# A change to a kernel

A Trainium2 kernel in Tile. Each change is traced through the code before it is run; then its result is given, and at the end why.

## The inputs

From the reference program:

~~~python
D_MODEL = 1024
BATCH = 1
SEQ = 512
DEPTH = 1
D_MIX = D_MODEL
D_A = D_MIX // 2
D_B = D_MIX - D_A
HEAD_DIM = 64
H_A = D_A // HEAD_DIM
H_B = D_B // HEAD_DIM
N_KV = 2
GQA = H_B // N_KV
D_KV = N_KV * HEAD_DIM
CHUNK = 128
CMP_BLOCK = 32
CMP_STRIDE = 16
CMP_HIDDEN = 256
SEL_BLOCK = 64
N_SELECT = 16
WINDOW = 512
Q_BLOCK = 128
N_GATES = 3
D_IN = 2 * D_A + D_B + 6 * D_KV + N_GATES * H_B
D_FF = int(math.ceil(8 * D_MODEL / 3 / 256)) * 256
EPS = 1e-6
NEG = -1e30
FORCE = 1e4
kernel_name = "hybrid_gmlp_nsa_parallel_heads"
_first_inputs = setup_inputs
_narrow_inputs = setup_inputs
~~~

The reference program's inputs, by name, type and shape:

~~~text
x: float32 [1, 512, 1024]
norm_mix_w: float32 [1, 1024]
w_in: float32 [1, 1024, 2328]
gmlp_norm_w: float32 [1, 512]
gmlp_ws: float32 [1, 8, 128, 128]
gmlp_bs: float32 [1, 8, 128]
cmp_pos_k: float32 [1, 32, 64]
cmp_pos_v: float32 [1, 32, 64]
cmp_k_w1: float32 [1, 2048, 256]
cmp_k_w2: float32 [1, 256, 64]
cmp_v_w1: float32 [1, 2048, 256]
cmp_v_w2: float32 [1, 256, 64]
gate_b: float32 [1, 24]
out_norm_a_w: float32 [1, 512]
out_norm_b_w: float32 [1, 512]
w_o: float32 [1, 1024, 1024]
norm_ffn_w: float32 [1, 1024]
w_gate: float32 [1, 1024, 2816]
w_up: float32 [1, 1024, 2816]
w_down: float32 [1, 2816, 1024]
final_norm_w: float32 [1024]
~~~

## The kernel

This version passes the check below. Lines that stand in the diff are not repeated here, as marked.

~~~python
from contextlib import ExitStack
import concourse.bass as bass
import concourse.tile as tile
from concourse import mybir
from concourse.masks import make_identity
from concourse._compat import with_exitstack
F32 = mybir.dt.float32
F32R = mybir.dt.float32r
AF = mybir.ActivationFunctionType
OP = mybir.AluOpType
AX = mybir.AxisListType
PSUM = bass.MemoryType.PSUM
EPS = 1e-6
NEG = -8e30
BIG = 3e38
P = 128
S = 512
NT = S // P
DM = 1024
KD = DM // P
DA = 512
HD = 64
NH = 8
NKV = 2
NCMP = 31
DFF = 2816
NFB = DFF // P
# ... lines 28 to 33 stand in the diff
    tc: tile.TileContext,
    x, norm_mix_w, w_in, gmlp_norm_w, gmlp_ws, gmlp_bs,
    cmp_pos_k, cmp_pos_v, cmp_k_w1, cmp_k_w2, cmp_v_w1, cmp_v_w2,
    gate_b, out_norm_a_w, out_norm_b_w, w_o, norm_ffn_w,
    w_gate, w_up, w_down, final_norm_w,
    out,
):
    nc = tc.nc
# ... lines 42 to 57 stand in the diff
        nc.vector.tensor_tensor(out=o, in0=a, in1=hi.bitcast(F32), op=OP.subtract)
    def copy_a(o, a):
# ... lines 60 to 77 stand in the diff
        nc.tensor.matmul(ps, lhsT=sl, rhs=mh, start=False, stop=last)
    def bcast_row(vec, n, name, tag=None):
# ... lines 80 to 98 stand in the diff
    nc.vector.memset(ones, 1.0)
    mhalf = cp.tile([P, 1], F32, name="mhalf")
    nc.vector.memset(mhalf, -0.5)
    maskw = cp.tile([P, S], F32, name="maskw")
    nc.gpsimd.memset(maskw, 0.0)
    nc.gpsimd.affine_select(out=maskw[:, S - P:], in_=maskw[:, S - P:], compare_op=OP.is_ge, fill=NEG,
                            base=0, pattern=[[-1, P]], channel_multiplier=1)
    cmask = cp.tile([P, NT, 32], F32, name="cmask")
    nc.gpsimd.memset(cmask, 0.0)
    nc.gpsimd.affine_select(out=cmask, in_=cmask, compare_op=OP.is_ge, fill=NEG,
                            base=-31, pattern=[[P, NT], [-16, 32]], channel_multiplier=1)
    valid = cp.tile([P, 1], F32, name="valid")
    nc.gpsimd.memset(valid, 1.0)
    nc.gpsimd.affine_select(out=valid, in_=valid, compare_op=OP.is_ge, fill=0.0,
                            base=-31, pattern=[[0, 1]], channel_multiplier=1)
# ... lines 114 to 169 stand in the diff
            for par in range(2):
                base = z[rows, par:par + 1]
# ... lines 172 to 230 stand in the diff
                nc.tensor.matmul(kc, lhsT=w2_sb[:, c], rhs=hid[:, c].rearrange("p (h n) -> p h n", h=NKV),
                                 start=(c == 0), stop=(c == 1))
            for par in range(2):
                A = KC[:, :, par, par * HD:par * HD + NCMP]
                B = KC[:, :, par, par * HD + 32:par * HD + 32 + NCMP]
                copy_a(A[0:HD], kc)
                copy_a(B[HD:P], kc)
                sub(A[HD:P], kc, A[0:HD])
                sub(B[0:HD], kc, A[0:HD])
        else:
            vc = cps[:NCMP, :, 0:HD]
            for h in range(NKV):
                for c in range(2):
                    nc.tensor.matmul(vc[:, h], lhsT=hid[:, c, h * NCMP:(h + 1) * NCMP], rhs=w2_sb[:, c],
# ... lines 245 to 250 stand in the diff
    nc.gpsimd.memset(gw.bitcast(F32), 0.0)
# ... lines 252 to 358 stand in the diff
        nc.vector.tensor_reduce(out=mx, in_=s, op=OP.max, axis=AX.X)
        nc.vector.tensor_tensor(out=s, in0=s, in1=mx.unsqueeze(2).to_broadcast([P, NH, 32]), op=OP.subtract)
        nc.scalar.activation(s, s, AF.Exp, scale=0.125)
        sm = small([P, NH], f"smc{i}", "smc")
        nc.vector.tensor_reduce(out=sm, in_=s, op=OP.add, axis=AX.X)
        nc.vector.reciprocal(sm, sm)
        if i == 0:
# ... lines 366 to 414 stand in the diff
                PT = t4([P, 2, S], F32R, f"PT_{name}")
                copy_a(PT[:rows, 0], ptf)
# ... lines 417 to 532 stand in the diff
        "gate_b", "out_norm_a_w", "out_norm_b_w", "w_o", "norm_ffn_w",
        "w_gate", "w_up", "w_down", "final_norm_w"]
_OUTS = [((1, 512, 1024), "float32")]
def kernel(**inputs):
    import numpy as _np
    import concourse.bacc as _bacc
    import concourse.tile as _tile
    from concourse import mybir as _mybir
    from concourse.bass_utils import run_bass_kernel_spmd as _run
    nc = _bacc.Bacc("TRN2", target_bir_lowering=False, num_devices=1)
    arrays, args = {}, []
    for name in _INS:
        a = _np.ascontiguousarray(inputs[name])
        arrays[f"in_{name}_dram"] = a
        args.append(nc.dram_tensor(f"in_{name}_dram", a.shape, _mybir.dt.from_np(a.dtype), kind="ExternalInput").ap())
    for i, (shape, dtype) in enumerate(_OUTS):
        dt = _mybir.dt.from_np(_np.dtype(dtype))
        args.append(nc.dram_tensor(f"out_{i}_dram", shape, dt, kind="ExternalOutput").ap())
    with _tile.TileContext(nc) as tc:
        hybrid_gmlp_nsa_kernel(tc, *args)
    r = _run(nc, [arrays], core_ids=[0])
    return r.results[0]["out_0_dram"]
~~~

## The check

Each version is built for the chip and then run in the instruction-level simulator with its race detector on. The run must end, and the outputs must be finite and agree with the reference within bounds. A version can fail by a data race, a semaphore race, a deadlock, NaN or inf, wrong values, a read of memory that it has not written, or a refusal by the build. The simulator fills memory that was never written with NaN and refuses most reads of bytes that still belong to an earlier tile. Tile gives a tile its slot at its first write; tiles of one tag take their slots in the order in which the code first writes them, while other ready work may be reordered; a deadlock over slots is found when the kernel is built. The race detector takes semaphore waits and drains, with what follows from them, as order. Queue order serves between TensorE's matmuls and transposes, except in the row-tile case below; on another engine it does not order a compute instruction's write after an earlier compute instruction's read, whatever the distance. It also counts as data races, when nothing orders them, two engines on one PSUM bank and 32-partition quadrant, reads included; two matmuls from different row tiles of one tiling mode into one bank and quadrant; and two Pool instructions in which different Q7 cores both read or both write the same 16 partitions, the cores being counted from each operand's start partition. A wait on an engine's compute instruction covers its earlier compute instructions. Most reads of SBUF or PSUM bytes last written under another tensor's name are refused, padding included.

## Change 1, to the kernel above

~~~diff
--- before.py
+++ after.py
@@ -28,6 +28,7 @@
 C_U, C_V, C_Q, C_KC, C_KS, C_KW, C_G = 0, 512, 1024, 1536, 1792, 2048, 2304
 NG = 24
 FFN_GROUPS = (12, 10)
+NBIG, NP, NRAW, NSPL, T4, T2 = 11, 3, 3, 4, 3, 5
 @with_exitstack
 def hybrid_gmlp_nsa_kernel(
     ctx: ExitStack,
@@ -42,16 +43,16 @@
     x, out = x[0], out[0]
     w_in, w_o, w_gate, w_up, w_down = w_in[0], w_o[0], w_gate[0], w_up[0], w_down[0]
     cp = ctx.enter_context(tc.tile_pool(name="consts", bufs=1))
-    bp = ctx.enter_context(tc.tile_pool(name="big", bufs=7))
+    bp = ctx.enter_context(tc.tile_pool(name="big", bufs=NBIG))
     wp = ctx.enter_context(tc.tile_pool(name="weights", bufs=2))
     tp = ctx.enter_context(tc.tile_pool(name="temps", bufs=3))
     sp = ctx.enter_context(tc.tile_pool(name="small", bufs=4))
-    def big(shape, dt, name):
-        return bp.tile(shape, dt, tag="big", name=name)
+    def b8(shape, dt, name):
+        return bp.tile(shape, dt, tag="b8", name=name)
     def t4(shape, dt, name):
-        return tp.tile(shape, dt, tag="t4", name=name, bufs=3)
+        return tp.tile(shape, dt, tag="t4", name=name, bufs=T4)
     def t2(shape, dt, name):
-        return tp.tile(shape, dt, tag="t2", name=name, bufs=4)
+        return tp.tile(shape, dt, tag="t2", name=name, bufs=T2)
     def small(shape, name, tag, bufs=4):
         return sp.tile(shape, F32, name=name, tag=tag, bufs=bufs)
     def sub(o, a, hi):
@@ -60,18 +61,21 @@
         nc.scalar.activation(o, a, AF.Copy)
     def scale_p(o, a, s):
         nc.gpsimd.tensor_scalar(out=o, in0=a, scalar1=s, scalar2=1.0, op0=OP.mult, op1=OP.mult)
-    def load_unit(parts, shape, name):
-        raw = wp.tile([P, *shape], F32, tag="wr", name=f"{name}_r")
-        for dst, src in parts:
-            nc.sync.dma_start(dst(raw), src)
-        hi = wp.tile([P, *shape], F32R, tag="wh", name=f"{name}_h")
-        lo = wp.tile([P, *shape], F32R, tag="wl", name=f"{name}_l")
-        copy_a(hi, raw)
-        sub(lo, raw, hi)
-        return hi, lo
+    def load_raw(src, shape, name):
+        raw = wp.tile([P, *shape], F32, tag="wr", name=f"{name}_r", bufs=NRAW)
+        nc.sync.dma_start(raw, src)
+        return raw
+    def split(raw, shape, name):
+        w = wp.tile([P, 2, *shape], F32R, tag="ws", name=f"{name}_s", bufs=NSPL)
+        copy_a(w[:, 0], raw)
+        sub(w[:, 1], raw, w[:, 0])
+        return w[:, 0], w[:, 1]
     def load_cols(w, r0, nk, c0, n, name):
         src = w[r0:r0 + nk * P, c0:c0 + n].rearrange("(k p) f -> p k f", p=P)
-        return load_unit([(lambda r: r, src)], [nk, n], name)
+        return split(load_raw(src, [nk, n], name), [nk, n], name)
+    def after(later, earlier):
+        tc.add_manual_dep(later.ins, earlier.ins.name,
+                          mybir.DependencyInfo(mybir.DependencyClass.NoSync, mybir.DependencyReason.DATA), reason="order")
     def mm3(ps, sh, sl, mh, ml, first, last):
         nc.tensor.matmul(ps, lhsT=sh, rhs=mh, start=first, stop=False)
         nc.tensor.matmul(ps, lhsT=sh, rhs=ml, start=False, stop=False)
@@ -80,19 +84,24 @@
         t = cp.tile([P, DM if tag else n], F32, name=name, tag=tag or name)[:, :n]
         nc.sync.dma_start(t, bass.AP(tensor=vec.tensor, offset=vec.offset, ap=[[0, P], [1, n]]))
         return t
-    x_sb = big([P, NT, DM], F32, "x_sb")
-    for t in range(NT):
-        nc.sync.dma_start(x_sb[:, t], x[t * P:(t + 1) * P])
+    x_sb = [b8([P, 2, DM], F32, f"x_sb{t}") for t in range(2)]
+    def xt(t):
+        return x_sb[t // 2][:, t % 2]
     wrow = t4([1, DM], F32, "wrow")
     nc.scalar.dma_start(wrow, norm_mix_w)
-    u_kcvc = load_cols(w_in, 0, KD, C_KC, 256, "w_kcvc")
+    wv_raw = []
+    for t in range(NT):
+        nc.sync.dma_start(xt(t), x[t * P:(t + 1) * P])
+        if t < NRAW:
+            wv_raw.append(load_raw(w_in[t * 256:(t + 1) * 256, C_V:C_V + 512].rearrange("(k p) f -> p k f", p=P),
+                                   [2, 512], f"wv{t}"))
     vec = cp.tile([80, P], F32, name="vec")
-    nc.scalar.dma_start(vec[0:4], out_norm_a_w[0].rearrange("(k p) -> k p", p=P))
-    nc.scalar.dma_start(vec[4:8], out_norm_b_w[0].rearrange("(k p) -> k p", p=P))
-    nc.scalar.dma_start(vec[8:16], gmlp_bs[0])
+    nc.gpsimd.dma_start(vec[0:4], out_norm_a_w[0].rearrange("(k p) -> k p", p=P))
+    nc.gpsimd.dma_start(vec[4:8], out_norm_b_w[0].rearrange("(k p) -> k p", p=P))
+    nc.gpsimd.dma_start(vec[8:16], gmlp_bs[0])
     for r0, pos in ((16, cmp_pos_k), (48, cmp_pos_v)):
         for c in range(2):
-            nc.scalar.dma_start(vec[r0:r0 + 32, c * HD:(c + 1) * HD], pos[0])
+            nc.gpsimd.dma_start(vec[r0:r0 + 32, c * HD:(c + 1) * HD], pos[0])
     ident = cp.tile([P, P], F32, name="ident")
     make_identity(nc, ident)
     ones = cp.tile([1, P], F32, name="ones")
@@ -114,56 +123,86 @@
     def rstd_of(ssq, n, name):
         ms = small([P, 1], f"ms_{name}", "ms", 8)
         nc.vector.tensor_scalar(out=ms, in0=ssq, scalar1=1.0 / n, scalar2=EPS, op0=OP.mult, op1=OP.add)
-        r = sp.tile([P, 1], F32, name=f"rstd_{name}", tag="rstd", bufs=8)
+        r = small([P, 1], f"rstd_{name}", "rstd", 8)
         nc.gpsimd.tensor_tensor(out=r, in0=ms, in1=mhalf, op=OP.pow)
         return r
     def square_sum(src, junk, name):
-        acc = sp.tile([P, 1], F32, name=f"ssq_{name}", tag="ssq", bufs=8)
+        acc = small([P, 1], f"ssq_{name}", "ssq", 8)
         nc.scalar.activation(junk, src, AF.Square, accum_out=acc)
         return acc
-    def norm_transpose(pool, tag, bufs, x_t, ssq, wb, dst_h, dst_l, t, name):
+    def norm_transpose(x_t, ssq, wb, xs, dst_h, dst_l, t, name):
         r = rstd_of(ssq, DM, name)
-        xs = t4([P, DM], F32, f"xs_{name}")
         for hf in range(2):
             c = slice(hf * 512, hf * 512 + 512)
-            nc.vector.scalar_tensor_tensor(out=xs[:, c], in0=x_t[:, c], scalar=r, in1=wb[hf],
+            nc.vector.scalar_tensor_tensor(out=xs[:, c], in0=x_t[:, c], scalar=r, in1=wb[:, c],
                                            op0=OP.mult, op1=OP.mult)
-            pt = pool.tile([P, 4, P], F32, tag=tag, name=f"pt_{name}_{hf}", bufs=bufs)
+            pt = bank("T", [P, 4, P], f"pt_{name}_{hf}")
             for k in range(4):
                 nc.tensor.transpose(pt[:, k], xs[:, (hf * 4 + k) * P:(hf * 4 + k + 1) * P], ident)
-            d = (slice(None), slice(hf * 4, hf * 4 + 4), slice(t * P, (t + 1) * P))
-            copy_a(dst_h[d], pt)
-            sub(dst_l[d], pt, dst_h[d])
+            d = (slice(None), slice(None), slice(t * P, (t + 1) * P))
+            copy_a(dst_h[hf][d], pt)
+            sub(dst_l[hf][d], pt, dst_h[hf][d])
     zp = tc.tile_pool(name="ps_z", bufs=1, space=PSUM, reuse_waits="tile")
     ps = zp.__enter__()
-    def bank(tag, bufs, shape, name):
-        return ps.tile(shape, F32, tag=tag, name=name, bufs=bufs)
-    wps = [bank("M", 5, [P, 512], f"wps{h}") for h in range(2)]
+    NB = {"M": 2, "S": 2, "T": 3, "O": 1, "G": 4, "D": 4}
+    def bank(tag, shape, name):
+        return ps.tile(shape, F32, tag=tag, name=name, bufs=NB[tag])
+    wbn = cp.tile([P, DM], F32, name="wbn", tag="wb")
     for h in range(2):
-        nc.tensor.matmul(wps[h], lhsT=ones, rhs=wrow[:, h * 512:h * 512 + 512], start=True, stop=True)
-    hT_h = big([P, KD, S], F32R, "hT_h")
-    hT_l = big([P, KD, S], F32R, "hT_l")
-    for t in range(NT):
-        junk = t4([P, DM], F32, f"junk{t}")
-        ssq = square_sum(x_sb[:, t], junk, f"x{t}")
-        norm_transpose(ps, "T", 3, x_sb[:, t], ssq, wps, hT_h, hT_l, t, f"x{t}")
-    vps = bank("T", 3, [P, 512], "vps")
+        wps = bank("S", [P, 512], f"wps{h}")
+        nc.tensor.matmul(wps, lhsT=ones, rhs=wrow[:, h * 512:h * 512 + 512], start=True, stop=True)
+        copy_a(wbn[:, h * 512:h * 512 + 512], wps)
+    hTh = [b8([P, 4, S], F32R, f"hTh{a}") for a in range(2)]
+    hTl = [b8([P, 4, S], F32R, f"hTl{a}") for a in range(2)]
+    for t in range(NT):
+        xs = t4([P, DM], F32, f"xs{t}")
+        ssq = square_sum(xt(t), xs, f"x{t}")
+        norm_transpose(xt(t), ssq, wbn, xs, hTh, hTl, t, f"x{t}")
+    def tokmajor(c0, name, tags, raws=()):
+        zs = [bank(tags[t], [P, 512], f"z_{name}{t}") for t in range(NT)]
+        units = []
+        for g in range(4):
+            if g < len(raws):
+                units.append(split(raws[g], [2, 512], f"w{name}{g}"))
+            else:
+                units.append(load_cols(w_in, g * 256, 2, c0, 512, f"w{name}{g}"))
+        for t in range(NT):
+            ts = slice(t * P, (t + 1) * P)
+            for g, (hi, lo) in enumerate(units):
+                for k in range(2):
+                    kk = g * 2 + k
+                    mm3(zs[t], hTh[kk // 4][:, kk % 4, ts], hTl[kk // 4][:, kk % 4, ts], hi[:, k], lo[:, k],
+                        kk == 0, kk == KD - 1)
+        return zs
+    vnh = b8([P, NT, DA], F32R, "vnh")
+    vnl = b8([P, NT, DA], F32R, "vnl")
+    zs = tokmajor(C_V, "v", "MMSS", wv_raw)
+    gwb = bcast_row(gmlp_norm_w, DA, "gwb", tag="wb2")
+    for t, z in enumerate(zs):
+        gv = t2([P, DA], F32, f"gv{t}")
+        nc.scalar.activation(gv, z, AF.Gelu_apprx_tanh)
+        vf = t2([P, DA], F32, f"vf{t}")
+        ssq = square_sum(gv, vf, f"v{t}")
+        r = rstd_of(ssq, DA, f"v{t}")
+        nc.vector.scalar_tensor_tensor(out=vf, in0=gv, scalar=r, in1=gwb, op0=OP.mult, op1=OP.mult)
+        copy_a(vnh[:, t], vf)
+        sub(vnl[:, t], vf, vnh[:, t])
+    vps = bank("T", [P, 512], "vps")
     nc.tensor.transpose(vps[:, :80], vec, ident[:80, :80])
     vecT = cp.tile([P, 80], F32, name="vecT")
     copy_a(vecT, vps[:, :80])
     w_a, w_b, bsT = vecT[:, 0:4], vecT[:, 4:8], vecT[:, 8:16]
     pos = {"k": vecT[:, 16:48], "v": vecT[:, 48:80]}
-    def fblock(unit, c0, name):
-        hi, lo = unit
-        z = bank("M", 5, [P, S], f"z_{name}")
+    def fblock(c0, name):
+        hi, lo = load_cols(w_in, 0, KD, c0, P, f"w_{name}")
+        z = bank("M", [P, S], f"z_{name}")
         for k in range(KD):
-            mm3(z, hi[:, k, c0:c0 + P], lo[:, k, c0:c0 + P], hT_h[:, k], hT_l[:, k], k == 0, k == KD - 1)
+            mm3(z, hi[:, k], lo[:, k], hTh[k // 4][:, k % 4], hTl[k // 4][:, k % 4], k == 0, k == KD - 1)
         return z
     NX = NKV * NCMP
-    X2b = big([P, 2, 16, 2, NX], F32R, "X2")
     X2 = {}
-    for kv_i, nm in enumerate(("k", "v")):
-        z = fblock(u_kcvc, kv_i * P, f"c{nm}")
+    def blocks(nm, c0):
+        z = fblock(c0, f"c{nm}")
         xf = t4([P, 16, NKV, NCMP], F32, f"xf_{nm}")
         for h in range(NKV):
             rows = slice(h * HD, (h + 1) * HD)
@@ -172,59 +211,43 @@
                 src = bass.AP(tensor=base.tensor, offset=base.offset, ap=[base.ap[0], [2, 16], [16, NCMP]])
                 pv = pos[nm][rows, par::2].unsqueeze(2).to_broadcast([HD, 16, NCMP])
                 nc.vector.tensor_tensor(out=xf[par * HD:(par + 1) * HD, :, h, :], in0=src, in1=pv, op=OP.add)
-        X2[nm] = X2b[:, kv_i]
+        X2[nm] = b8([P, 16, 2, NX], F32R, f"X2_{nm}")
         xff = xf.rearrange("p c h n -> p c (h n)")
         copy_a(X2[nm][:, :, 0, :], xff)
         sub(X2[nm][:, :, 1, :], xff, X2[nm][:, :, 0, :])
-    KAB = big([P, NKV, 2, 2, S], F32R, "KAB")
-    Vt = cp.tile([P, 2, NT, NKV, P], F32R, name="Vt")
-    QS = big([P, NH, S], F32R, "QS")
-    def keys(br, z):
-        for kv in range(NKV):
-            rows = slice(kv * HD, (kv + 1) * HD)
-            A, B = KAB[:, kv, 0, br], KAB[:, kv, 1, br]
-            copy_a(A[0:HD], z[rows])
-            copy_a(B[HD:P], z[rows])
-            hi = A[0:HD] if kv == 0 else B[HD:P]
-            sub(A[HD:P], z[rows], hi)
-            sub(B[0:HD], z[rows], hi)
-    def values(br, z):
-        vT = t2([P, S], F32, f"vT{br}")
-        copy_a(vT, z)
-        pt = bank("T", 3, [P, NT * NKV, HD], f"ptv{br}")
-        for j in range(NT):
-            nc.tensor.transpose(pt[:, 2 * j:2 * j + 2, :], vT[:, j * P:(j + 1) * P], ident)
-        v = Vt[:, br].rearrange("p j k c -> p (j k) c")
-        copy_a(v[:, :, 0:HD], pt)
-        sub(v[:, :, HD:P], pt, v[:, :, 0:HD])
-    for br, c0 in ((0, C_KS), (1, C_KW)):
-        u = load_cols(w_in, 0, KD, c0, 256, f"w_kv{br}")
-        keys(br, fblock(u, 0, f"k{br}"))
-        values(br, fblock(u, P, f"v{br}"))
     sel = cp.tile([2 * NX, NX], F32, name="sel")
     nc.vector.tensor_tensor(out=sel, in0=ident[:2 * NX, 0:NX], in1=ident[:2 * NX, NX:2 * NX], op=OP.add)
     KC = cp.tile([P, NKV, 2, P], F32R, name="KC")
     VC = cp.tile([32, NKV, P], F32R, name="VC")
     nc.gpsimd.memset(KC.bitcast(F32), 0.0)
     nc.gpsimd.memset(VC.bitcast(F32), 0.0)
-    for nm, w1, w2 in (("k", cmp_k_w1, cmp_k_w2), ("v", cmp_v_w1, cmp_v_w2)):
-        w2_sb = cp.tile([P, 2, HD], F32, name=f"w2_{nm}")
-        nc.sync.dma_start(w2_sb, w2[0].rearrange("(k p) d -> p k d", p=P))
-        pre = bank("M", 5, [P, 512], f"pre_{nm}")
-        for g in range(2):
-            hi, lo = load_cols(w1[0], g * 1024, 8, 0, 256, f"w1{nm}{g}")
-            for c in range(8):
-                lhs = X2[nm][:, g * 8 + c].rearrange("p a n -> p (a n)")
-                nc.tensor.matmul(pre[:2 * NX, :256], lhsT=lhs, rhs=hi[:, c], start=(g == 0 and c == 0), stop=False)
-                nc.tensor.matmul(pre[:2 * NX, :256], lhsT=lhs, rhs=lo[:, c], start=False, stop=(g == 1 and c == 7))
+    W1 = {"k": cmp_k_w1, "v": cmp_v_w1}
+    W2 = {"k": cmp_k_w2, "v": cmp_v_w2}
+    PRE, W2S = {}, {}
+    def compress_part(nm, g):
+        if g == 0:
+            PRE[nm] = bank("O", [P, 512], f"pre_{nm}")
+            W2S[nm] = cp.tile([P, 2, HD], F32, name=f"w2_{nm}")
+            nc.sync.dma_start(W2S[nm], W2[nm][0].rearrange("(k p) d -> p k d", p=P))
+        raw = load_raw(W1[nm][0, g * 512:(g + 1) * 512].rearrange("(c p) f -> p c f", p=P), [4, 256], f"w1{nm}{g}")
+        w = wp.tile([P, 4, 2, 256], F32R, tag="ws", name=f"w1{nm}{g}_s", bufs=NSPL)
+        copy_a(w[:, :, 0], raw)
+        sub(w[:, :, 1], raw, w[:, :, 0])
+        for c in range(4):
+            cc = g * 4 + c
+            nc.tensor.matmul(PRE[nm][:2 * NX], lhsT=X2[nm][:, cc].rearrange("p a n -> p (a n)"),
+                             rhs=w[:, c].rearrange("p a f -> p (a f)"), start=(cc == 0), stop=(cc == 15))
+    def compress_end(nm):
+        pre, w2_sb = PRE[nm], W2S[nm]
         pre_sb = t2([P, 256], F32, f"pre_sb_{nm}")
         copy_a(pre_sb[:2 * NX], pre[:2 * NX, :256])
-        hps = bank("M", 5, [P, 2, NX], f"hps_{nm}")
+        nc.vector.tensor_tensor(out=pre_sb[:2 * NX], in0=pre[:2 * NX, 256:], in1=pre_sb[:2 * NX], op=OP.add)
+        hps = bank("T", [P, 2, NX], f"hps_{nm}")
         for c in range(2):
             nc.tensor.matmul(hps[:, c], lhsT=pre_sb[:2 * NX, c * P:(c + 1) * P], rhs=sel, start=True, stop=True)
         hid = t2([P, 2, NX], F32, f"hid_{nm}")
         nc.scalar.activation(hid, hps, AF.Gelu_apprx_tanh)
-        cps = bank("M", 5, [P, NKV, NCMP + 33], f"cps_{nm}")
+        cps = bank("T", [P, NKV, NCMP + 33], f"cps_{nm}")
         if nm == "k":
             kc = cps[:HD, :, 0:NCMP]
             for c in range(2):
@@ -245,6 +268,47 @@
                                      start=(c == 0), stop=(c == 1))
             copy_a(VC[:NCMP, :, 0:HD], vc)
             sub(VC[:NCMP, :, HD:P], vc, VC[:NCMP, :, 0:HD])
+    KAB = [b8([P, 2, 2, S], F32R, f"KAB{kv}") for kv in range(NKV)]
+    Vt = b8([P, 2, NT, NKV, P], F32R, "Vt")
+    QS = [b8([P, 4, S], F32R, f"QS{kv}") for kv in range(NKV)]
+    def keys(br, z):
+        for kv in range(NKV):
+            rows = slice(kv * HD, (kv + 1) * HD)
+            A, B = KAB[kv][:, 0, br], KAB[kv][:, 1, br]
+            copy_a(A[0:HD], z[rows])
+            copy_a(B[HD:P], z[rows])
+            hi = A[0:HD] if kv == 0 else B[HD:P]
+            sub(A[HD:P], z[rows], hi)
+            sub(B[0:HD], z[rows], hi)
+    def values(br, z):
+        vT = t2([P, S], F32, f"vT{br}")
+        copy_a(vT, z)
+        pt = bank("T", [P, NT * NKV, HD], f"ptv{br}")
+        for j in range(NT):
+            nc.tensor.transpose(pt[:, 2 * j:2 * j + 2, :], vT[:, j * P:(j + 1) * P], ident)
+        v = Vt[:, br].rearrange("p j k c -> p (j k) c")
+        copy_a(v[:, :, 0:HD], pt)
+        sub(v[:, :, HD:P], pt, v[:, :, 0:HD])
+    def queries(b):
+        z = fblock(C_Q + b * P, f"q{b}")
+        Q, e = QS[b // 2], 2 * (b % 2)
+        copy_a(Q[0:HD, e], z[0:HD])
+        copy_a(Q[HD:P, e + 1], z[HD:P])
+        sub(Q[HD:P, e], z[0:HD], Q[0:HD, e])
+        sub(Q[0:HD, e + 1], z[HD:P], Q[HD:P, e + 1])
+    blocks("k", C_KC)
+    blocks("v", C_KC + P)
+    work = [lambda: keys(0, fblock(C_KS, "k0")), lambda: values(0, fblock(C_KS + P, "v0")),
+            lambda: queries(0), lambda: queries(1), lambda: queries(2), lambda: queries(3),
+            lambda: keys(1, fblock(C_KW, "k1")), lambda: values(1, fblock(C_KW + P, "v1"))]
+    for g in range(4):
+        work[g]()
+        compress_part("k", g)
+    compress_end("k")
+    for g in range(4):
+        work[4 + g]()
+        compress_part("v", g)
+    compress_end("v")
     g_raw = t2([P, KD, NG], F32, "g_raw")
     nc.sync.dma_start(g_raw, w_in[:, C_G:C_G + NG].rearrange("(k p) f -> p k f", p=P))
     gw = t4([P, KD, P], F32R, "gw")
@@ -252,107 +316,39 @@
     copy_a(gw[:, :, 0:NG], g_raw)
     sub(gw[:, :, 32:32 + NG], g_raw, gw[:, :, 0:NG])
     gb = bcast_row(gate_b, NG, "gb")
-    zg = bank("M", 5, [P, S], "zg")
+    zg = bank("M", [P, S], "zg")
     for k in range(KD):
-        nc.tensor.matmul(zg, lhsT=gw[:, k], rhs=hT_h[:, k], start=(k == 0), stop=False)
-        nc.tensor.matmul(zg, lhsT=gw[:, k], rhs=hT_l[:, k], start=False, stop=(k == KD - 1))
+        nc.tensor.matmul(zg, lhsT=gw[:, k], rhs=hTh[k // 4][:, k % 4], start=(k == 0), stop=False)
+        nc.tensor.matmul(zg, lhsT=gw[:, k], rhs=hTl[k // 4][:, k % 4], start=False, stop=(k == KD - 1))
     gT = t2([64, S], F32, "gT")
     copy_a(gT, zg[:64])
-    ptg = bank("T", 3, [P, NT, 64], "ptg")
+    ptg = bank("T", [P, NT, 64], "ptg")
     for t in range(NT):
         nc.tensor.transpose(ptg[:, t], gT[:, t * P:(t + 1) * P], ident[:64, :64])
     gates = cp.tile([P, NT, NG], F32, name="gates")
     gs = cp.tile([P, NT, NG], F32, name="gs")
     nc.vector.tensor_tensor(out=gs, in0=ptg[:, :, 0:NG], in1=gb.unsqueeze(1).to_broadcast([P, NT, NG]), op=OP.add)
     nc.vector.tensor_tensor(out=gs, in0=ptg[:, :, 32:32 + NG], in1=gs, op=OP.add)
-    for qu in range(2):
-        u = load_cols(w_in, 0, KD, C_Q + qu * 256, 256, f"w_q{qu}")
-        for b in range(2):
-            z = fblock(u, b * P, f"q{qu}{b}")
-            e = qu * 4 + b * 2
-            copy_a(QS[0:HD, e], z[0:HD])
-            copy_a(QS[HD:P, e + 1], z[HD:P])
-            sub(QS[HD:P, e], z[0:HD], QS[0:HD, e])
-            sub(QS[0:HD, e + 1], z[HD:P], QS[HD:P, e + 1])
-    ws = t4([P, NH, P], F32, "ws")
-    nc.sync.dma_start(ws, gmlp_ws[0].rearrange("h t s -> t h s"))
-    nc.gpsimd.affine_select(out=ws, in_=ws, compare_op=OP.is_ge, fill=0.0, base=0,
-                            pattern=[[0, NH], [-1, P]], channel_multiplier=1)
-    wsT = big([P, 2, NH, P], F32R, "wsT")
-    ua = big([P, NT, DA], F32, "ua")
-    for hf in range(2):
-        pt = bank("T", 3, [P, 4, P], f"ptws{hf}")
-        for k in range(4):
-            nc.tensor.transpose(pt[:, k], ws[:, hf * 4 + k], ident)
-        copy_a(wsT[:, 0, hf * 4:hf * 4 + 4], pt)
-        sub(wsT[:, 1, hf * 4:hf * 4 + 4], pt, wsT[:, 0, hf * 4:hf * 4 + 4])
-    gwb = bcast_row(gmlp_norm_w, DA, "gwb", tag="wb")
-    def tokmajor(c0, name):
-        zs = [bank("M", 5, [P, 512], f"z_{name}{t}") for t in range(NT)]
-        for g in range(2):
-            hi, lo = load_cols(w_in, g * 512, 4, c0, 512, f"w_{name}{g}")
-            for t in range(NT):
-                ts = slice(t * P, (t + 1) * P)
-                for k in range(4):
-                    kk = g * 4 + k
-                    mm3(zs[t], hT_h[:, kk, ts], hT_l[:, kk, ts], hi[:, k], lo[:, k], kk == 0, kk == KD - 1)
-        return zs
-    vn = big([P, 2, NT, DA], F32R, "vn")
-    for t, z in enumerate(tokmajor(C_V, "v")):
-        gv = t2([P, DA], F32, f"gv{t}")
-        nc.scalar.activation(gv, z, AF.Gelu_apprx_tanh)
-        vf = t2([P, DA], F32, f"vf{t}")
-        ssq = square_sum(gv, vf, f"v{t}")
-        r = rstd_of(ssq, DA, f"v{t}")
-        nc.vector.scalar_tensor_tensor(out=vf, in0=gv, scalar=r, in1=gwb, op0=OP.mult, op1=OP.mult)
-        copy_a(vn[:, 0, t], vf)
-        sub(vn[:, 1, t], vf, vn[:, 0, t])
-    for t, z in enumerate(tokmajor(C_U, "u")):
-        nc.scalar.activation(ua[:, t], z, AF.Gelu_apprx_tanh)
-    for h2 in range(NH // 2):
-        sv = bank("M", 5, [P, 2, NT, HD], f"sv{h2}")
-        for hh in range(2):
-            h = h2 * 2 + hh
-            c = slice(h * HD, (h + 1) * HD)
-            mm3(sv[:, hh], wsT[:, 0, h], wsT[:, 1, h], vn[:, 0, :, c], vn[:, 1, :, c], True, True)
-            nc.vector.scalar_tensor_tensor(out=ua[:, :, c], in0=sv[:, hh], scalar=bsT[:, h:h + 1],
-                                           in1=ua[:, :, c], op0=OP.add, op1=OP.mult)
+    ua = b8([P, NT, DA], F32, "ua")
+    for t, z in enumerate(tokmajor(C_U, "u", "MMSS")):
+        u_done = nc.scalar.activation(ua[:, t], z, AF.Gelu_apprx_tanh)
     nc.scalar.activation(gs, gs, AF.Exp, scale=-1.0)
     nc.vector.tensor_scalar(out=gs, in0=gs, scalar1=1.0, scalar2=None, op0=OP.add)
     nc.vector.reciprocal(gates, gs)
-    mix_h = big([P, KD, S], F32R, "mix_h")
-    mix_l = big([P, KD, S], F32R, "mix_l")
-    for t in range(NT):
-        junk = t2([P, DA], F32, f"junka{t}")
-        ssq = square_sum(ua[:, t], junk, f"a{t}")
-        r = rstd_of(ssq, DA, f"a{t}")
-        nc.vector.tensor_scalar(out=ua[:, t], in0=ua[:, t], scalar1=r, scalar2=None, op0=OP.mult)
-    for k in range(4):
-        pt = bank("T", 3, [P, NT, P], f"pta{k}")
-        for t in range(NT):
-            nc.tensor.transpose(pt[:, t], ua[:, t, k * P:(k + 1) * P], ident)
-        pf = pt.rearrange("p t c -> p (t c)")
-        nc.scalar.activation(mix_h[:, k], pf, AF.Copy, scale=w_a[:, k:k + 1])
-        nc.vector.scalar_tensor_tensor(out=mix_l[:, k], in0=pf, scalar=w_a[:, k:k + 1],
-                                       in1=mix_h[:, k].bitcast(F32), op0=OP.mult, op1=OP.subtract)
-    zp.__exit__(None, None, None)
-    ap_ = tc.tile_pool(name="ps_a", bufs=1, space=PSUM, reuse_waits="tile")
-    ps = ap_.__enter__()
     STs = []
     for p in range(4):
-        st = bank("M", 2, [P, S], f"st{p}")
+        st = bank("M", [P, S], f"st{p}")
         kv = p // 2
-        nc.tensor.matmul(st, lhsT=KC[:, kv, 0], rhs=QS[:, 2 * p], start=True, stop=False)
-        nc.tensor.matmul(st, lhsT=KC[:, kv, 1], rhs=QS[:, 2 * p + 1], start=False, stop=True)
-        st_sb = t2([P, S], F32, f"st_sb{p}")
+        nc.tensor.matmul(st, lhsT=KC[:, kv, 0], rhs=QS[kv][:, 2 * (p % 2)], start=True, stop=False)
+        nc.tensor.matmul(st, lhsT=KC[:, kv, 1], rhs=QS[kv][:, 2 * (p % 2) + 1], start=False, stop=True)
+        st_sb = tp.tile([P, S], F32, tag="st", name=f"st_sb{p}", bufs=4)
         copy_a(st_sb, st)
         STs.append(st_sb)
-    PC = []
-    for i in range(NT):
-        pt = bank("T", 2, [P, NH, 2, 32], f"ptc{i}")
+    def cmp_probs(i):
+        pt = bank("T", [P, NH, 2, 32], f"ptc{i}")
         for p in range(4):
             nc.tensor.transpose(pt[:, 2 * p:2 * p + 2], STs[p][:, i * P:(i + 1) * P], ident)
-        s = cp.tile([P, NH, 32], F32, name=f"sc{i}")
+        s = sp.tile([P, NH, 32], F32, tag="sc", name=f"sc{i}", bufs=2)
         nc.vector.tensor_tensor(out=s, in0=pt[:, :, 0], in1=cmask[:, i].unsqueeze(1).to_broadcast([P, NH, 32]), op=OP.add)
         nc.vector.tensor_tensor(out=s, in0=pt[:, :, 1], in1=s, op=OP.add)
         mx = small([P, NH], f"mxc{i}", "mxc")
@@ -366,49 +362,26 @@
             nc.vector.tensor_scalar(out=sm, in0=sm, scalar1=valid, scalar2=None, op0=OP.mult)
         nc.vector.tensor_tensor(out=sm, in0=sm, in1=gates[:, i, 0:NH], op=OP.mult)
         nc.vector.tensor_tensor(out=s, in0=s, in1=sm.unsqueeze(2).to_broadcast([P, NH, 32]), op=OP.mult)
-        PC.append(s)
+        return s
+    mixah = b8([P, 4, S], F32R, "mixah")
+    mixal = b8([P, 4, S], F32R, "mixal")
+    mixbh = b8([P, 4, S], F32R, "mixbh")
+    mixbl = b8([P, 4, S], F32R, "mixbl")
     rstd_b = [None] * NT
     for i in range(NT):
         n = (i + 1) * P
+        pc = cmp_probs(i)
         oraw = t2([P, 4, P], F32, f"oraw{i}")
         for kv in range(NKV):
             g = f"{i}_{kv}"
-            Pt = big([P, 4, 2, S], F32, f"P_{g}")
-            nm = small([P, 4, 2], f"nm_{g}", "nm")
-            sm = small([P, 4, 2], f"sm_{g}", "sm")
-            for hh in range(4):
-                h = kv * 4 + hh
-                q = QS[:, h, i * P:(i + 1) * P]
-                if i < 2:
-                    sb = bank("S", 3, [P, 2, n], f"s_{g}_{hh}")
-                    for a in range(2):
-                        nc.tensor.matmul(sb, lhsT=q, rhs=KAB[:, kv, a, :, :n], start=(a == 0), stop=(a == 1))
-                    sbr = [sb[:, 0], sb[:, 1]]
-                else:
-                    sbr = []
-                    for br in range(2):
-                        sb = bank("S", 3, [P, n], f"s_{g}_{hh}{br}")
-                        for a in range(2):
-                            nc.tensor.matmul(sb, lhsT=q, rhs=KAB[:, kv, a, br, :n], start=(a == 0), stop=(a == 1))
-                        sbr.append(sb)
-                for br in range(2):
-                    pr = Pt[:, hh, br, :n]
-                    nc.vector.tensor_tensor_reduce(out=pr, in0=sbr[br], in1=maskw[:, S - n:], scale=-0.125, scalar=BIG,
-                                                   op0=OP.add, op1=OP.min, accum_out=nm[:, hh, br:br + 1])
-                    nc.scalar.activation(pr, pr, AF.Exp, bias=nm[:, hh, br:br + 1], scale=-1.0,
-                                         accum_out=sm[:, hh, br:br + 1])
-            nc.vector.reciprocal(sm, sm)
-            nc.vector.tensor_tensor(out=sm, in0=sm,
-                                    in1=gates[:, i, NH:3 * NH].rearrange("p (b h) -> p h b", b=2)[:, kv * 4:kv * 4 + 4],
-                                    op=OP.mult)
-            for hh in range(4):
-                for br in range(2):
-                    pr = Pt[:, hh, br, :n]
-                    scale_p(pr, pr, sm[:, hh, br:br + 1])
-            o = bank("O", 1, [P, 4, P], f"o_{g}")
+            o = bank("O", [P, 4, P], f"o_{g}")
             of = o.rearrange("p h c -> p (h c)")
+            def softmax(sb, pr, nm, sm):
+                nc.vector.tensor_tensor_reduce(out=pr, in0=sb, in1=maskw[:, S - n:], scale=-0.125, scalar=BIG,
+                                               op0=OP.add, op1=OP.min, accum_out=nm)
+                nc.scalar.activation(pr, pr, AF.Exp, bias=nm, scale=-1.0, accum_out=sm)
             def pv(src, rows, v, first, last, name):
-                pt = bank("T", 2, [P, 4, P], f"ptp_{name}")
+                pt = bank("T", [P, 4, P], f"ptp_{name}")
                 for hh in range(4):
                     nc.tensor.transpose(pt[:rows, hh], src(hh), ident)
                 ptf = pt.rearrange("p h c -> p (h c)")[:rows]
@@ -417,116 +390,167 @@
                 sub(PT[:rows, 1], ptf, PT[:rows, 0])
                 for a in range(2):
                     nc.tensor.matmul(of, lhsT=v, rhs=PT[:rows, a], start=(first and a == 0), stop=(last and a == 1))
-            pv(lambda hh: PC[i][:, kv * 4 + hh], 32, VC[:, kv], True, False, f"{g}_c")
-            for j in range(i + 1):
-                for br in range(2):
-                    pv(lambda hh: Pt[:, hh, br, j * P:(j + 1) * P], P, Vt[:, br, j, kv], False,
-                       j == i and br == 1, f"{g}_{j}{br}")
+            nbr = 2 if i < 2 else 1
+            for b0 in range(0, 2, nbr):
+                Pt = bp.tile([P, 4, nbr, n], F32, tag="P", name=f"P_{g}_{b0}", bufs=NP)
+                nm = small([P, 4, nbr], f"nm_{g}_{b0}", "nm")
+                sm = small([P, 4, nbr], f"sm_{g}_{b0}", "sm")
+                for hh in range(4):
+                    q = QS[kv][:, hh, i * P:(i + 1) * P]
+                    sb = bank("S", [P, nbr, n], f"s_{g}_{hh}{b0}")
+                    for a in range(2):
+                        nc.tensor.matmul(sb, lhsT=q, rhs=KAB[kv][:, a, b0:b0 + nbr, :n], start=(a == 0), stop=(a == 1))
+                    for br in range(nbr):
+                        softmax(sb[:, br], Pt[:, hh, br], nm[:, hh, br:br + 1], sm[:, hh, br:br + 1])
+                nc.vector.reciprocal(sm, sm)
+                gt = gates[:, i, NH:3 * NH].rearrange("p (b h) -> p h b", b=2)[:, kv * 4:kv * 4 + 4, b0:b0 + nbr]
+                nc.vector.tensor_tensor(out=sm, in0=sm, in1=gt, op=OP.mult)
+                for hh in range(4):
+                    for br in range(nbr):
+                        scale_p(Pt[:, hh, br], Pt[:, hh, br], sm[:, hh, br:br + 1])
+                for j in range(i + 1):
+                    for br in range(nbr):
+                        pv(lambda hh: Pt[:, hh, br, j * P:(j + 1) * P], P, Vt[:, b0 + br, j, kv],
+                           b0 + br == 0 and j == 0, False, f"{g}_{j}{b0 + br}")
+            pv(lambda hh: pc[:, kv * 4 + hh], 32, VC[:, kv], False, True, f"{g}_c")
             ol = t2([HD, 4, P], F32, f"ol_{g}")
             copy_a(ol, o[HD:P])
             for par in range(2):
                 nc.vector.tensor_tensor(out=oraw[par * HD:(par + 1) * HD, 2 * kv:2 * kv + 2],
                                         in0=o[0:HD, par::2], in1=ol[:, par::2], op=OP.add)
-        pt = bank("T", 2, [P, 4, P], f"pto{i}")
+        pt = bank("T", [P, 4, P], f"pto{i}")
         for k in range(4):
             nc.tensor.transpose(pt[:, k], oraw[:, k], ident)
         junk = t2([P, 4, P], F32, f"junko{i}")
         ssq = square_sum(pt, junk, f"o{i}")
         rstd_b[i] = rstd_of(ssq, DA, f"o{i}")
-        d = (slice(None), slice(4, 8), slice(i * P, (i + 1) * P))
+        d = (slice(None), slice(None), slice(i * P, (i + 1) * P))
         nc.vector.tensor_tensor(out=oraw, in0=oraw, in1=w_b.unsqueeze(2).to_broadcast([P, 4, P]), op=OP.mult)
-        copy_a(mix_h[d], oraw)
-        sub(mix_l[d], oraw, mix_h[d])
-    x2 = big([P, NT, DM], F32, "x2")
-    for t in range(NT):
-        nc.sync.dma_start(x2[:, t], x[t * P:(t + 1) * P])
-    for part in range(2):
-        us = [load_unit([(lambda r: r, w_o[part * 512 + g * 256:part * 512 + (g + 1) * 256].rearrange("(k p) f -> p k f", p=P))],
-                        [2, DM], f"wo{part}{g}") for g in range(2)]
+        copy_a(mixbh[d], oraw)
+        sub(mixbl[d], oraw, mixbh[d])
+    ws = t4([P, NH, P], F32, "ws")
+    after(nc.sync.dma_start(ws, gmlp_ws[0].rearrange("h t s -> t h s")), u_done)
+    nc.gpsimd.affine_select(out=ws, in_=ws, compare_op=OP.is_ge, fill=0.0, base=0,
+                            pattern=[[0, NH], [-1, P]], channel_multiplier=1)
+    wsT = b8([P, 2, NH, P], F32R, "wsT")
+    for hf in range(2):
+        pt = bank("M", [P, 4, P], f"ptws{hf}")
+        for k in range(4):
+            nc.tensor.transpose(pt[:, k], ws[:, hf * 4 + k], ident)
+        copy_a(wsT[:, 0, hf * 4:hf * 4 + 4], pt)
+        sub(wsT[:, 1, hf * 4:hf * 4 + 4], pt, wsT[:, 0, hf * 4:hf * 4 + 4])
+    for h2 in range(NH // 2):
+        sv = bank("M", [P, 2, NT, HD], f"sv{h2}")
+        for hh in range(2):
+            h = h2 * 2 + hh
+            c = slice(h * HD, (h + 1) * HD)
+            mm3(sv[:, hh], wsT[:, 0, h], wsT[:, 1, h], vnh[:, :, c], vnl[:, :, c], True, True)
+            nc.vector.scalar_tensor_tensor(out=ua[:, :, c], in0=sv[:, hh], scalar=bsT[:, h:h + 1],
+                                           in1=ua[:, :, c], op0=OP.add, op1=OP.mult)
+    for t in range(NT):
+        junk = t2([P, DA], F32, f"junka{t}")
+        ssq = square_sum(ua[:, t], junk, f"a{t}")
+        r = rstd_of(ssq, DA, f"a{t}")
+        nc.vector.tensor_scalar(out=ua[:, t], in0=ua[:, t], scalar1=r, scalar2=None, op0=OP.mult)
+    for k in range(4):
+        pt = bank("M", [P, NT, P], f"pta{k}")
+        for t in range(NT):
+            nc.tensor.transpose(pt[:, t], ua[:, t, k * P:(k + 1) * P], ident)
+        pf = pt.rearrange("p t c -> p (t c)")
+        nc.scalar.activation(mixah[:, k], pf, AF.Copy, scale=w_a[:, k:k + 1])
+        nc.vector.scalar_tensor_tensor(out=mixal[:, k], in0=pf, scalar=w_a[:, k:k + 1],
+                                       in1=mixah[:, k].bitcast(F32), op0=OP.mult, op1=OP.subtract)
+    x2p = [b8([P, 2, DM], F32, f"x2_{a}") for a in range(2)]
+    x2 = [x2p[t // 2][:, t % 2] for t in range(NT)]
+    for t in range(NT):
+        after(nc.sync.dma_start(x2[t], x[t * P:(t + 1) * P]), u_done)
+    for part, (mh, ml) in enumerate(((mixah, mixal), (mixbh, mixbl))):
+        us = [[load_cols(w_o, part * 512 + g * 256, 2, hf * 512, 512, f"wo{part}{hf}{g}") for g in range(2)] for hf in range(2)]
         for t in range(NT):
             ts = slice(t * P, (t + 1) * P)
             for hf in range(2):
                 c = slice(hf * 512, hf * 512 + 512)
-                po = bank("M", 2, [P, 512], f"po{part}{t}{hf}")
+                po = bank("M", [P, 512], f"po{part}{t}{hf}")
                 for k in range(4):
-                    kk = part * 4 + k
-                    hi, lo = us[k // 2]
-                    mm3(po, mix_h[:, kk, ts], mix_l[:, kk, ts], hi[:, k % 2, c], lo[:, k % 2, c], k == 0, k == 3)
+                    hi, lo = us[hf][k // 2]
+                    mm3(po, mh[:, k, ts], ml[:, k, ts], hi[:, k % 2], lo[:, k % 2], k == 0, k == 3)
                 if part == 0:
-                    nc.vector.tensor_tensor(out=x2[:, t, c], in0=po, in1=x2[:, t, c], op=OP.add)
+                    nc.vector.tensor_tensor(out=x2[t][:, c], in0=po, in1=x2[t][:, c], op=OP.add)
                 else:
-                    nc.vector.scalar_tensor_tensor(out=x2[:, t, c], in0=po, scalar=rstd_b[t], in1=x2[:, t, c],
+                    nc.vector.scalar_tensor_tensor(out=x2[t][:, c], in0=po, scalar=rstd_b[t], in1=x2[t][:, c],
                                                    op0=OP.mult, op1=OP.add)
     fwb = bcast_row(norm_ffn_w, DM, "fwb", tag="wb")
-    h2_h = big([P, KD, S], F32R, "h2_h")
-    h2_l = big([P, KD, S], F32R, "h2_l")
-    def two_squares(t, name):
-        s2 = sp.tile([P, 2], F32, name=f"s2_{name}", tag="s2", bufs=4)
+    h2h = [b8([P, 4, S], F32R, f"h2h{a}") for a in range(2)]
+    h2l = [b8([P, 4, S], F32R, f"h2l{a}") for a in range(2)]
+    def two_squares(t, junk, name):
+        s2 = small([P, 2], f"s2_{name}", "s2")
         for hf in range(2):
-            junk = t2([P, 512], F32, f"junk_{name}{hf}")
-            nc.scalar.activation(junk, x2[:, t, hf * 512:hf * 512 + 512], AF.Square, accum_out=s2[:, hf:hf + 1])
-        ssq = sp.tile([P, 1], F32, name=f"ssq_{name}", tag="ssq", bufs=8)
+            c = slice(hf * 512, hf * 512 + 512)
+            nc.scalar.activation(junk[:, c], x2[t][:, c], AF.Square, accum_out=s2[:, hf:hf + 1])
+        ssq = small([P, 1], f"ssq_{name}", "ssq", 8)
         nc.vector.tensor_tensor(out=ssq, in0=s2[:, 0:1], in1=s2[:, 1:2], op=OP.add)
         return ssq
     for t in range(NT):
-        ssq = two_squares(t, f"f{t}")
-        norm_transpose(ps, "T", 2, x2[:, t], ssq, [fwb[:, 0:512], fwb[:, 512:]], h2_h, h2_l, t, f"f{t}")
-    ap_.__exit__(None, None, None)
+        xs = t4([P, DM], F32, f"xf{t}")
+        ssq = two_squares(t, xs, f"f{t}")
+        norm_transpose(x2[t], ssq, fwb, xs, h2h, h2l, t, f"f{t}")
+    zp.__exit__(None, None, None)
     fp = tc.tile_pool(name="ps_f", bufs=1, space=PSUM, reuse_waits="tile")
     ps = fp.__enter__()
     f0 = 0
     onw = None
     for gi, nb in enumerate(FFN_GROUPS):
+        last_group = gi == len(FFN_GROUPS) - 1
         acts = []
         for b in range(nb):
             f = f0 + b
-            srcs = [(lambda r, a=a: r[:, :, a, :], w[:, f * P:(f + 1) * P].rearrange("(k p) c -> p k c", p=P))
-                    for a, w in ((0, w_gate), (1, w_up))]
-            hi, lo = load_unit(srcs, [KD, 2, P], f"wgu{f}")
             pg = []
-            for a in range(2):
-                z = bank("G", 4, [P, S], f"gu{f}{a}")
+            for a, w in ((0, w_gate), (1, w_up)):
+                hi, lo = load_cols(w, 0, KD, f * P, P, f"w{'gu'[a]}{f}")
+                z = bank("G", [P, S], f"gu{f}{a}")
                 for k in range(KD):
-                    mm3(z, hi[:, k, a], lo[:, k, a], h2_h[:, k], h2_l[:, k], k == 0, k == KD - 1)
+                    mm3(z, hi[:, k], lo[:, k], h2h[k // 4][:, k % 4], h2l[k // 4][:, k % 4], k == 0, k == KD - 1)
                 pg.append(z)
             sg = t2([P, S], F32, f"sg{f}")
             nc.scalar.activation(sg, pg[0], AF.Silu)
             nc.vector.tensor_tensor(out=sg, in0=pg[1], in1=sg, op=OP.mult)
-            if b % 4 == 0:
-                acts.append(big([P, 4, 2, S], F32R, f"act{f}"))
-            at = acts[-1][:, b % 4]
+            if b % 2 == 0:
+                if b // 2 < NP:
+                    acts.append(bp.tile([P, 2, 2, S], F32R, tag="P", name=f"act{f}", bufs=NP))
+                else:
+                    acts.append(b8([P, 2, 2, S], F32R, f"act{f}"))
+            at = acts[-1][:, b % 2]
             copy_a(at[:, 0], sg)
             sub(at[:, 1], sg, at[:, 0])
-        if gi == len(FFN_GROUPS) - 1:
+        if last_group:
             onw = bcast_row(final_norm_w, DM, "onw", tag="wb")
-        last_group = gi == len(FFN_GROUPS) - 1
         for hf in range(2):
             c = slice(hf * 512, hf * 512 + 512)
-            pd = [bank("D", 4, [P, 512], f"pd{gi}{hf}{t}") for t in range(NT)]
-            units = []
-            b = 0
-            while b < nb:
-                n = min(4, nb - b)
-                units.append((b, n, load_cols(w_down, (f0 + b) * P, n, hf * 512, 512, f"wd{gi}{hf}{b}")))
-                b += n
-            for ui, (b0, n, (hi, lo)) in enumerate(units):
+            pd = [bank("D", [P, 512], f"pd{gi}{hf}{t}") for t in range(NT)]
+            units = [load_cols(w_down, (f0 + b) * P, 2, hf * 512, 512, f"wd{gi}{hf}{b}") for b in range(0, nb, 2)]
+            tail = NSPL if last_group and hf == 1 else 1
+            chunks = [[u] for u in range(len(units) - tail)] + [list(range(len(units) - tail, len(units)))]
+            for us in chunks:
                 for t in range(NT):
                     ts = slice(t * P, (t + 1) * P)
-                    for k in range(n):
-                        b = b0 + k
-                        at = acts[b // 4][:, b % 4]
-                        mm3(pd[t], at[:, 0, ts], at[:, 1, ts], hi[:, k], lo[:, k], b == 0, b == nb - 1)
+                    for u in us:
+                        hi, lo = units[u]
+                        for k in range(2):
+                            b = 2 * u + k
+                            at = acts[u][:, k]
+                            mm3(pd[t], at[:, 0, ts], at[:, 1, ts], hi[:, k], lo[:, k], b == 0, b == nb - 1)
             for t in range(NT):
-                nc.vector.tensor_tensor(out=x2[:, t, c], in0=pd[t], in1=x2[:, t, c], op=OP.add)
+                nc.vector.tensor_tensor(out=x2[t][:, c], in0=pd[t], in1=x2[t][:, c], op=OP.add)
         f0 += nb
     for t in range(NT):
-        ssq = two_squares(t, f"y{t}")
+        junk = t4([P, DM], F32, f"junky{t}")
+        ssq = two_squares(t, junk, f"y{t}")
         r = rstd_of(ssq, DM, f"y{t}")
         for hf in range(2):
             c = slice(hf * 512, hf * 512 + 512)
-            nc.vector.scalar_tensor_tensor(out=x2[:, t, c], in0=x2[:, t, c], scalar=r, in1=onw[:, c],
+            nc.vector.scalar_tensor_tensor(out=x2[t][:, c], in0=x2[t][:, c], scalar=r, in1=onw[:, c],
                                            op0=OP.mult, op1=OP.mult)
-            nc.sync.dma_start(out[t * P:(t + 1) * P, c], x2[:, t, c])
+            nc.sync.dma_start(out[t * P:(t + 1) * P, c], x2[t][:, c])
     fp.__exit__(None, None, None)
 _INS = ["x", "norm_mix_w", "w_in", "gmlp_norm_w", "gmlp_ws", "gmlp_bs",
         "cmp_pos_k", "cmp_pos_v", "cmp_k_w1", "cmp_k_w2", "cmp_v_w1", "cmp_v_w2",
~~~

### Trace

1. The diff by hunk.
- Constants and pools: `big` (7 bufs) becomes `b8` (11) plus tag `P` (3); `t2` goes to 5, and `wr`/`wh`/`wl` become `wr` (3) and `ws` (4). `after` is new.
- Loads: x in two tiles, three early `wv_raw`, `vec` loads on Pool.
- PSUM: one pool for the front and attention, M2 S2 T3 O1; then G4 D4.
- Norm: `wbn` is copied to SBUF, hT is halved, and `xs` doubles as the junk output.
- V projection first; the compress parts are interleaved with key, value and query work.
- Attention: `P` tiles, the compressed branch last into `o`, and gMLP mixing afterwards.
- w_o, FFN and down projection: 4 KiB units and two-block act tiles.

2. Does SBUF still fit? Bytes per partition:
- b8: every full shape is 8192 (x 2·1024·4, KAB 2·2·512·4, Vt 2·4·2·128·4) and X2 is 7936, so 11·8192 = 90112.
- P: 4·2·256·4 or 4·512·4 = 8192, so 24576.
- wr 12288, ws 4·8192 = 32768, t4 12288, t2 10240, st 4·2048 = 8192. Running sum 190464.
- consts: 17824, with `wb` and `wb2` at 4096 each and Vt gone.
- small: `sc` 2048 and statistics 640.

The total is 210976. The old code: 114688 + 49152 + 12288 + 8192 + 26016 (consts with Vt 8192 and sc 4096) + 640 = 210976. The two are equal, and the Trainium skill's SBUF page leaves about 208 KiB (212992) usable. Padding the small tiles to 32 bytes adds about 830, below the limit. It fits.

3. PSUM: 2+2+3+1 = 8 banks. `zp.__exit__` precedes `fp`, then 4+4 = 8. The widest tile is `sb` at i=1: 2·256 = 512 fp32, one bank.

4. b8 slots, in first-write order: x0, x1, hTh0, hTl0, hTh1, hTl1, vnh, vnl, X2_k, X2_v make 10. `keys(0)` writes KAB0 (11) and KAB1, which takes an x slot, free after `norm_transpose`. Vt takes the other x slot. Live: hT 4, vn 2, X2 2, KAB 2, Vt 1 = 11.

`queries(0)` is `work[2]` and writes QS0, the twelfth. Is that a deadlock? X2_k's remaining readers are `compress_part("k", 2)` and `("k", 3)`, later in the code. They need `wr`, `ws`, bank O and X2_k, but neither QS0 nor an M bank. z_q0 and z_q1 hold both M banks; `w_q0` and `w_q1` are consumed by their fblocks. So the two parts are ready work that may move ahead. X2_k is then released and QS0 is written. No cycle.

5. The same at QS1 (`work[4]`): live are hT 4, vn 2, X2_v, KAB 2, Vt, QS0 = 11. QS1 waits for X2_v, read until `compress_part("v", 3)`. z_q2 and z_q3 hold M, so fblock k1 and v1 block, each keeping a `ws` slot (w_k1, w_v1). w1v2 and w1v3 need two more; all four fit in `NSPL` = 4. The `wr` tiles leave at their splits. PRE["v"] takes O after `compress_end("k")`, which uses only T and t2. So v2 and v3 run, X2_v goes, QS1 comes. This is the tightest place, and it closes.

6. `ua`: live are hT 4, vn 2, KAB 2, Vt, QS 2 = 11, so `ua` is twelfth. Its writers read z_u0..3, which lie in M, M, S, S, four separate banks. All four groups can finish without `ua`; then the hT tiles are released. The four units need four `ws` slots, exactly present. Afterwards live = 8; mixbh, mixbl and wsT bring 11. mixah waits for wsT, vn or KAB, none of which needs mixah. x2 comes later still.

7. FFN: x2 2, h2 4, acts 3 in b8 = 9, then 2 more = 11. P acts of group 1 wait for group 0's down matmuls, earlier in the code. Down units: six against four slots, consumed one at a time with `tail` 1. In the last half, five units: u0 alone, then four together with t outermost, exactly `NSPL`. `start` falls at b == 0 and `stop` at b == nb-1 for each pd. Correct.

8. Front end: wv0..2 fill `wr`; the fourth load follows `split(raws[0])` and nothing else claims `wr` between. wps uses S, is copied into `wbn`, then z_v2 and z_v3 use S. `xs` is written by Square, then wholly by the scale; `rstd_of` depends on that same activation, so the order is also a data order.

9. Compression values: `lhsT` has 2·62 = 124 columns, `rhs` is `w[:, c]` as hi then lo, 512 wide. Then `pre_sb` = left + right, one PSUM input for VectorE, and `sel` adds the hi and lo rows. Chunk cc = 4g+c matches rows g·512 + c·128 + p. Same sum as before.

10. `o` accumulation: `start` only for b0+br == 0 and j == 0, a == 0. For i=0 it runs (j0,br0), (j0,br1), then compressed with `stop`. For i=3 all j of branch 0, then branch 1, then compressed. The PSUM page's rule, that the first matmul clears the bank's bits, holds because every pv writes the whole of `of`. The compressed pv reads 32 rows of VC (memset and written) and `PT[:32]`, just written. It was in this bank before too, at the other end of the group, and queue order serves between these matmuls.

11. Indices: QS[b//2] with e = 2·(b%2) reproduces heads 0..7; `QS[kv][:, 2*(p%2)]` matches 2p. The gate slice `[kv*4:kv*4+4, b0:b0+nbr]` has the shape of sm. vec rows 0..79 are all written, both halves.

12. `after`: is the direction reversed, giving a cycle? `issue_after` is described as an edge to the earlier instruction from the later; `add_manual_dep(from, to.name)` gets `later.ins` and `earlier.ins.name`, the same direction. It only delays, since u_done needs neither ws nor x2.

13. Repeated names: `wu0_s` arises in `tokmajor` and in the FFN. The old code already had `z_v0` twice in one pool, from `fblock` and from `tokmajor`, and built, so repetition is accepted. `rstd` has 8 slots; o0..3 persist while a0..3 pass through, exactly 8, and f0 follows a's release. `sc` 2, `st` 4 and `wb` (wbn, fwb, onw in turn) suffice.

14. Weighing: no data fault was found. The riskiest new access is the write of QS1 with eleven b8 tiles live; it is closed by `compress_part` using bank O and four `ws` slots, with no M bank. The residual doubt is the scheduler's handling of that twelfth tile, and the thin space margin. The forecast is that the version passes.

Verdict before the run: it passes the check (chance of passing: 85 in 100).

### Result

The version passed the check.

## Why change 1 passed

A near version deadlocked:

~~~text
DeadlockException: Deadlock detected!
Tile act10_3332 (needed by I-3333, InstActivation from kernel.py::61) is waiting for a slot of tag 'b8' of pool 'big' (bufs=11); all of that tag's slots are held by act0_2677, act2_2808, act4_2939, act6_3070, act8_3201, h2h0_2502, h2h1_2503, h2l0_2504, h2l1_2505, x2_0_2230, x2_1_2231.
Tile pd010_3582 (needed by I-3616, InstMatmult from kernel.py::80) is waiting for a slot of tag 'D' of pool 'ps_f' (bufs=4); all of that tag's slots are held by pd000_3400, pd001_3401, pd002_3402, pd003_3403.
[cut]
~~~

From that version to this one:

~~~diff
--- before.py
+++ after.py
@@ -516,5 +516,8 @@
             nc.vector.tensor_tensor(out=sg, in0=pg[1], in1=sg, op=OP.mult)
             if b % 2 == 0:
-                acts.append(b8([P, 2, 2, S], F32R, f"act{f}"))
+                if b // 2 < NP:
+                    acts.append(bp.tile([P, 2, 2, S], F32R, tag="P", name=f"act{f}", bufs=NP))
+                else:
+                    acts.append(b8([P, 2, 2, S], F32R, f"act{f}"))
             at = acts[-1][:, b % 2]
             copy_a(at[:, 0], sg)
~~~

The place that could most easily break is `b8` in the FFN. `x2` (2 tiles) lives to the end, and `h2h`/`h2l` (4) are read by every gate and up block of both groups. That leaves 5 of 11 slots, while the first group of 12 blocks needs 6 act tiles.

The line `if b // 2 < NP:` sends three act tiles per group to tag `P`, which attention no longer needs. The first group then takes 3 in `b8` (9 held) and the second takes 2 more, at most 11.

Without that line the message shows act0 to act8, the four h2 tiles and the two x2 tiles holding all 11, with act10 waiting at its `copy_a`. pd000 to pd003 cannot finish without act10's blocks. pd010, the `hf` 1 tile, waits for their D slots. The act tiles are not free until `hf` 1 has read them, so the cycle closes.

The deciding rule comes from the message and the code: a tile waiting for a slot must not be needed by the readers that would free one. The build found this cycle, so nothing reached a chip.

The trace in hindsight. The forecast was right. Step 7 decided it: "acts 3 in b8 = 9, then 2 more = 11" is the count whose alternative, 2 + 4 + 6 = 12, deadlocked. It did not quote `if b // 2 < NP:`. Step 14 ranked the QS1 write as riskiest; the near version deadlocked over the FFN slots instead.

The space sum of 210976, the counts of 11 in steps 4 to 6 and the four `ws` slots recount. Step 12 rested on an inferred argument direction. The pass settles that doubt and those on the twelfth `b8` tile and the space margin, as far as build and simulator go.

To carry over. When tiles move to smaller slots of a shared tag, count the tiles held until the last reader of each phase against `bufs`. In a two-pass loop, check whether the second pass must read a tile before its slot frees while the first pass still needs one more.
